# A change to a kernel

A Trainium2 kernel in raw Bass. Each change is traced through the code before it is run; then its result is given, and at the end why.

## The inputs

From the reference program:

~~~python
D_MODEL = 1024
BATCH = 1
SEQ = 1024
DEPTH = 2
DEC_BATCH = 8
DEC_SEQ = 1
PAST_LEN = 256
PAGE_SIZE = 128
N_LAYERS_A = DEPTH // 2
N_LAYERS_B = DEPTH - N_LAYERS_A
HEADS_A = 8
DK_A = 128
DV_A = 128
KEY_W_A = HEADS_A * DK_A
VAL_W_A = HEADS_A * DV_A
QKV_W_A = 2 * KEY_W_A + VAL_W_A
PROJ_W_A = QKV_W_A + VAL_W_A + 2 * HEADS_A
CONV_W = 4
GDN_CHUNK = 64
BRANCH_WINDOWS = (128, 512, 2048)
BRANCH_DILATIONS = (1, 4, 16)
N_BRANCH = 3
HEADS_B = 8
KV_HEADS_B = 2
GQA_B = HEADS_B // KV_HEADS_B
HEAD_DIM_B = 64
Q_W_B = N_BRANCH * HEADS_B * HEAD_DIM_B
KV_W_B = N_BRANCH * 2 * KV_HEADS_B * HEAD_DIM_B
OUT_W_B = HEADS_B * HEAD_DIM_B
Q_BLOCK = 128
D_FF = 4 * D_MODEL
EPS = 1e-6
kernel_name = 'yoco_gdn_dilated_alibi_decoder_step'
_drawn_inputs = setup_inputs
def setup_inputs(seed: int = 0) -> dict:
    key = jax.random.key(seed)
    ks = jax.random.split(key, 24)
    f32 = jnp.float32
    nrm = lambda k, shape, s: jax.random.normal(k, shape, f32) * s
    gain = lambda k, shape: 1.0 + 0.02 * jax.random.normal(k, shape, f32)
    dt = jnp.exp(jax.random.uniform(ks[5], (N_LAYERS_A, HEADS_A), f32, np.log(1e-3), np.log(1e-1)))
    return {
        'x_prompt': nrm(ks[0], (BATCH, SEQ, D_MODEL), 1.0),
        'x_sample': nrm(ks[1], (DEC_BATCH, DEC_SEQ, D_MODEL), 1.0),
        'state_a_rec': nrm(ks[2], (N_LAYERS_A, DEC_BATCH, HEADS_A, DK_A, DV_A), 0.1),
        'state_a_conv': nrm(ks[3], (N_LAYERS_A, DEC_BATCH, CONV_W - 1, QKV_W_A), 1.0),
        'cache_b0_kv': nrm(ks[4], (DEC_BATCH, min(BRANCH_WINDOWS[0], PAST_LEN), 2, KV_HEADS_B, HEAD_DIM_B), 1.0),
        'cache_b1_kv': nrm(ks[6], (DEC_BATCH, min(BRANCH_WINDOWS[1], PAST_LEN), 2, KV_HEADS_B, HEAD_DIM_B), 1.0),
        'cache_b2_kv': nrm(ks[7], (DEC_BATCH, min(BRANCH_WINDOWS[2], PAST_LEN), 2, KV_HEADS_B, HEAD_DIM_B), 1.0),
        'norm_mix': gain(ks[8], (DEPTH, D_MODEL)),
        'norm_mlp': gain(ks[9], (DEPTH, D_MODEL)),
        'w_in_a': nrm(ks[10], (N_LAYERS_A, D_MODEL, PROJ_W_A), D_MODEL ** -0.5),
        'conv_a': nrm(ks[11], (N_LAYERS_A, CONV_W, QKV_W_A), CONV_W ** -0.5),
        'a_log': jnp.log(jax.random.uniform(ks[12], (N_LAYERS_A, HEADS_A), f32, 1.0, 16.0)),
        'dt_bias': dt + jnp.log(-jnp.expm1(-dt)),
        'norm_o_a': gain(ks[13], (N_LAYERS_A, DV_A)),
        'w_out_a': nrm(ks[14], (N_LAYERS_A, VAL_W_A, D_MODEL), VAL_W_A ** -0.5),
        'norm_kv': gain(ks[15], (D_MODEL,)),
        'w_kv': nrm(ks[16], (D_MODEL, KV_W_B), D_MODEL ** -0.5),
        'w_q_b': nrm(ks[17], (N_LAYERS_B, D_MODEL, Q_W_B), D_MODEL ** -0.5),
        'w_o_b': nrm(ks[18], (N_LAYERS_B, OUT_W_B, D_MODEL), OUT_W_B ** -0.5),
        'w_up': nrm(ks[19], (DEPTH, D_MODEL, D_FF), D_MODEL ** -0.5),
        'w_down': nrm(ks[20], (DEPTH, D_FF, D_MODEL), D_FF ** -0.5),
        'norm_final': gain(ks[21], (D_MODEL,)),
    }
def setup_inputs(seed=0):
    import zlib
    import numpy as np
    out = dict(_drawn_inputs(seed))
    spreads = {}
    factors = {'norm_o_a': 4.694, 'norm_kv': 22.384, 'norm_final': 20.314, 'norm_mlp': 3.748}
    for name, (base, spread) in spreads.items():
        noise = np.random.default_rng([zlib.crc32(name.encode()), seed]).standard_normal(out[name].shape)
        drawn = base * np.exp(spread * noise) if base else spread * noise
        out[name] = __import__('jax').numpy.asarray(drawn.astype(out[name].dtype))
    for name, factor in factors.items():
        out[name] = (out[name] * factor).astype(out[name].dtype)
    return out
~~~

## The kernel

This version passes the check below. Parts that the changes do not touch are left out, as marked.

~~~python
from collections import namedtuple
from contextlib import ExitStack, contextmanager
import numpy as np
import concourse.bass as bass
from concourse import mybir
F32 = mybir.dt.float32
F32R = mybir.dt.float32r
BF16 = mybir.dt.bfloat16
ALU = mybir.AluOpType
ACT = mybir.ActivationFunctionType
AXX = mybir.AxisListType.X
P = 128
D_MODEL = 1024
SEQ = 1024
# ... lines 15 to 18 left out
KT = D_MODEL // P
CH = SEQ // P
HALF = 512
NT = SEQ + NS
CUTS = (0, 352, 704, NT)
THIRDS = [slice(CUTS[n], CUTS[n + 1]) for n in range(3)]
HD = 64
# ... lines 26 to 34 left out
UW = 4
# ... lines 36 to 66 left out
def tile_of(i):
    b, tile = 2 - i // 8, i % 8
    return b, tile, i % 2, 1 if b == 2 or (b == 1 and tile % 2 == 0) or tile == 0 else 2
# ... lines 70 to 78 left out
    def __init__(self, eng, sem, room=()):
        self.eng, self.sem = eng, sem
# ... lines 81 to 84 left out
    def value(self, name):
        n = self.n.get(name, self.first(name))
        assert n > 0, name
        return n if self.turn is None else n + self.turn * self.per.get(name, 0)
    def skip(self, name, n=1):
        self.n[name] = self.n.get(name, self.first(name)) + n
    def next(self, name, n=1):
        self.skip(name, n)
        return self.value(name)
    def add(self, name, n=1):
        self.skip(name, n)
        self.last = name
        return n
# ... lines 98 to 113 left out
def build(nc, t):
    ctx = ExitStack()
    made = {}
    def sem(name):
        if name not in made:
            made[name] = ctx.enter_context(nc.semaphore(name))
        return made[name]
    offset = [1152]
    def at(name, shape, dt, where=None, word=4):
        size = int(np.prod(shape[1:])) * word
        if where is None:
            place = offset[0]
            offset[0] += -(-size // 32) * 32
        else:
            place = where[0]
            where[0] += -(-size // 32) * 32
            assert where[0] <= where[1], (name, where)
        return nc.alloc_sbuf_tensor_at(name, list(shape), dt, offset=place)
# ... lines 132 to 147 left out
    region = offset[0]
    END = 229368
# ... lines 150 to 205 left out
    assert a[0] <= region + 4 * 3 * (NT + 4)
    slot_2 = 1152 + 2 * UW * HALF * 4
    first_sq = [at(f"first_sq{n}", [P, UW, SEQ], F32, [slot_2 + n * RING * UW * HALF * 4, END]) for n in range(2)]
    s_state = [at(f"s_state{n}", [P, HEADS // 2, NS, P], F32, [slot_2 + n * RING * UW * HALF * 4, END]) for n in range(2)]
    half = UW * NT * 4
    o_in = at("o_in", [P, UW, NT], F32, [x_start + KT * NT * 4, region])
    x_half = [at(f"x_half{n}", [P, UW, NT], F32, [x_start + n * KT * NT * 4 + half, region]) for n in range(2)]
    a = area()
    a[0] += KT * NT * 4
    u_hi = at("u_hi", [P, UW, NT], F32R, a)
    u_lo = at("u_lo", [P, UW, NT], F32R, a)
    relu = at("relu", [P, 352], F32, a)
    a = [region + 2 * KT * NT * 4 + 1408, END]
# ... lines 219 to 224 left out
    prob_t = at("prob_t", [P, 2, 8, P], F32, a)
    bias = at("bias", [P, 8, 2 * P], F32, a)
    o_out = at("o_out", [P, 2, OW], F32, a)
# ... lines 228 to 234 stand in the diff
    s_q = at("s_q", [P, 4 * BRANCH, NS], F32, a)
    dist = at("dist", [P, 3, P], F32, a)
    slopes = at("slopes", [P, BRANCH, 8], F32, a)
    stats = at("stats", [P, 3, 2, 8], F32, a)
    merge_stats = at("merge_stats", [P, 2, 2, 2, 8], F32, a)
    share = at("share", [P, 4, BRANCH, 8], F32, a)
    total = at("total", [P, 5, 8], F32, a)
# ... lines 242 to 249 stand in the diff
    part = at("part", [P, 2, 8 * HD], F32, area(region + 4 * CH * P))
    a = [x_start, region]
    x_b = at("x_b", [P, KT, NT], F32, a)
    u_hi_b = at("u_hi_b", [P, UW, NT], F32R, a)
    u_lo_b = at("u_lo_b", [P, UW, NT], F32R, a)
    a = area()
    x_hi_b = at("x_hi_b", [P, KT, NT], F32R, a)
    x_lo_b = at("x_lo_b", [P, KT, NT], F32R, a)
    layers = (Layer(x, x_hi, x_lo, u_hi, u_lo), Layer(x_b, x_hi_b, x_lo_b, u_hi_b, u_lo_b))
    a = [x_start, x_start + KT * NT * 4]
# ... lines 260 to 268 left out
    psum = ctx.enter_context(nc.psum_tensor("psum", [P, 8, HALF], F32))
# ... lines 270 to 272 left out
    halves = [slice(0, HALF), slice(HALF, SEQ)]
# ... lines 274 to 288 left out
    def hc(h):
        return slice(4 * h, 4 * h + 4)
# ... lines 291 to 316 left out
    def _(sp):
        L = Lane(sp, sem, room=["raw_free", "q_tile_free", "merge_free"])
# ... lines 319 to 343 left out
        def save_x(third):
            sp.wait_ge(sem("x_ready"), L.next("x_ready", KT))
            sp.dma_start(t["x_mid"][:, :, THIRDS[third]], x[:, :, THIRDS[third]]
            ).then_inc(sem("x_saved"), L.add("x_saved", 16))
# ... lines 348 to 354 stand in the diff
            third, tile = divmod(n, 4)
            d = DIL[b]
            sp.wait_ge(sem("product_free"), L.next("product_free"))
# ... lines 358 to 360 left out
        def load_query(i):
            b, tile, par, _ = tile_of(i)
# ... lines 363 to 366 left out
            sp.dma_start(q_tile[:, par], t["q"][:, 4 * b:4 * b + 4, tile * P:(tile + 1) * P]
            ).then_inc(sem(f"part{par}_landed"), L.add(f"part{par}_landed", 16))
        def load_merge(c):
            rows = slice(c * P, (c + 1) * P)
            sp.wait_ge(sem("merge_free"), L.next("merge_free"))
            sp.dma_start(merge[:, c % 2], t["att"][rows, :, 0:8 * HD]
            ).then_inc(sem(f"merge{c % 2}_landed"), L.add(f"merge{c % 2}_landed", 16))
            sp.dma_start(merge_stats[:, c % 2].rearrange("p b m s -> p b (m s)"), t["att"][rows, :, 8 * HD:]
            ).then_inc(sem(f"merge{c % 2}_landed"), L.add(f"merge{c % 2}_landed", 16))
        def attention_traffic():
            for part in range(2):
                weight(U_KVQ + 2, part)
            L.skip("x_ready", 4 * KT)
            for third in range(3):
# ... lines 381 to 387 stand in the diff
            for b in (2, 1):
                store_keys(b)
            for part in range(2):
# ... lines 391 to 445 left out
        for part in range(2):
# ... lines 447 to 466 left out
        for part in range(2):
# ... lines 468 to 483 left out
    def _(act):
        L = Lane(act, sem, room=["square_free"])
        lay = layers[0]
        def split_hi(unit, slot, parts=(0, 1)):
            for part in parts:
                act.wait_ge(sem(f"raw{part}_landed"), L.next(f"raw{part}_landed", 16))
                for k in range(2):
                    done = act.activation(w_hi[:, slot, 2 * part + k], w_raw[:, part, k], ACT.Copy,
                                          scale=gains[:, unit * UW + 2 * part + k:unit * UW + 2 * part + k + 1])
                done.then_inc(sem("weight_half_hi"), L.add("weight_half_hi"))
        def skip(*banks):
            for b in banks:
                L.skip(f"bank{b}_full"), L.skip(f"bank{b}_free")
# ... lines 497 to 504 left out
        def norm_root(third):
# ... lines 506 to 508 left out
            ).then_inc(sem("bank3_free"), L.add("bank3_free"))
# ... lines 510 to 550 left out
        for third, b in enumerate((6, 7, 5)):
            act.wait_ge(sem(f"bank{b}_full"), L.next(f"bank{b}_full"))
            act.activation(ab_feat[:, THIRDS[third]], psum[0:4 * HEADS, b, 0:width(third)], ACT.Copy
            ).then_inc(sem(f"bank{b}_free"), L.add(f"bank{b}_free"))
# ... lines 555 to 560 left out
        act.sem_inc(sem("bank4_free"), L.add("bank4_free"))
# ... lines 562 to 580 left out
        def tap0(head, n, cols):
            act.activation(conv_out(head, n)[:, cols], pre[:, n, cols], ACT.Copy,
                           scale=cw[:, head * 12 + n * 4:head * 12 + n * 4 + 1]
# ... lines 584 to 597 left out
        def front(head):
            last = head == HEADS - 1
            blk = blk_of(head)
            def keys(h):
                for c in range(4 * h, 4 * h + 4):
                    done = act.activation(k_tok[:, c], psum[:, 3 + h, (c % 4) * P:(c % 4 + 1) * P], ACT.Copy,
                                          scale=gt[:, 4, head * CH + c:head * CH + c + 1])
                done.then_inc(sem(f"bank{3 + h}_free"), L.add(f"bank{3 + h}_free"))
            for h in range(2):
                act.wait_ge(sem(f"bank{3 + h}_full"), L.next(f"bank{3 + h}_full"))
# ... lines 608 to 622 left out
            for h in range(2):
                L.skip(f"bank{6 + h}_full")
                act.wait_ge(sem(f"bank{6 + h}_free"), L.next(f"bank{6 + h}_free"))
# ... lines 626 to 637 left out
            for h, b in enumerate((4, 6)):
                act.wait_ge(sem(f"bank{b}_full"), L.next(f"bank{b}_full"))
                act.activation(v_conv[:, halves[h]], psum[:, b], ACT.Square
                ).then_inc(sem(f"bank{b}_free"), L.add(f"bank{b}_free"))
            act.wait_ge(sem("bank6_free"), L.value("bank6_free"))
            act.sem_inc(sem("q_squares_ready"), L.add("q_squares_ready"))
            act.wait_ge(sem("product_free"), L.next("product_free", 3))
        def samples_norms():
            act.wait_ge(sem("s_sums_full"), L.next("s_sums_full"))
            act.activation(s_u[:, 0:2], psum[:, 2, 0:2 * HEADS * NS].rearrange("p (k n) -> p k n", k=2), ACT.Sqrt,
                           bias=eps[:, 0:1]).then_inc(sem("s_norms_ready"), L.add("s_norms_ready"))
# ... lines 649 to 651 left out
        def levels(head):
            last = head == HEADS - 1
            for level in range(1, LEVELS + 1):
# ... lines 655 to 670 left out
                if level == 5:
                    act.activation(s_z[:, head], z_g[:, SEQ:NT], ACT.Copy).then_inc(sem("act_order"), L.add("act_order"))
# ... lines 673 to 689 left out
        def recurrence(head):
# ... lines 691 to 712 left out
                    act.wait_ge(sem("bank7_free"), L.next("bank7_free"))
# ... lines 714 to 720 left out
            act.wait_ge(sem("bank3_free"), L.value("bank3_free"))
            act.dma_start(t["p_rec"][:, head:head + 1], state[:].unsqueeze(1)
            ).then_inc(sem("state_stored"), L.add("state_stored", 16))
            act.wait_ge(sem("bank7_free"), L.next("bank7_free"))
# ... lines 725 to 788 left out
        def attention_layer():
# ... lines 790 to 798 left out
            def keep_values(b, h, bank):
                act.wait_ge(sem(f"bank{bank}_full"), L.next(f"bank{bank}_full"))
                act.activation(v_keys[:, b % 2, hc(h)], psum[:, bank].rearrange("p (c n) -> p c n", n=P), ACT.Copy
                ).then_inc(sem(f"bank{bank}_free"), L.add(f"bank{bank}_free"))
# ... lines 803 to 807 left out
            def turned(cur, hs):
                if cur[3] == 2:
                    act.wait_ge(sem("bank5_full"), L.next("bank5_full"))
                    act.activation(prob_t[:, 0, hc(hs)], psum[:, 5].rearrange("p (c n) -> p c n", n=P), ACT.Copy
                    ).then_inc(sem("bank5_free"), L.add("bank5_free"))
            def exps(step, nxt, hs):
# ... lines 814 to 820 stand in the diff
                                   bias=at_stats[:, 0, n:n + 1], accum_out=at_stats[:, 1, n:n + 1]
                    ).then_inc(sem("probs_ready"), L.add("probs_ready"))
            def store_outputs(cur):
                b, tile, par, _ = cur
# ... lines 825 to 827 left out
                for g in range(2):
                    rows = slice(g * HD, (g + 1) * HD)
                    if b == 1:
                        dst = t["att"][:, 0].rearrange("(n r) w -> n r w", r=4)[
                            par * P + g * HD:par * P + (g + 1) * HD, tile // 2:tile // 2 + 1]
                    else:
                        dst = t["att"][:, 1].rearrange("(n r) w -> n r w", r=16)[:, 2 * tile + g:2 * tile + g + 1]
                    act.dma_start(dst, o_out[rows, par].unsqueeze(1)
                    ).then_inc(sem(f"out{par}_stored"), L.add(f"out{par}_stored", 16))
# ... lines 837 to 839 left out
                act.wait_ge(sem("bank7_full"), L.next("bank7_full")), L.skip("bank7_full")
                act.activation(out_t[step > 16], psum[:, 7], ACT.Copy).then_inc(sem("bank7_free"), L.add("bank7_free"))
# ... lines 842 to 845 left out
            for step in range(STEPS):
                prev = tile_of(step - 2) if step > 1 else None
                cur = tile_of(step - 1) if 0 < step < 25 else None
                nxt = tile_of(step) if step < 24 else None
# ... lines 850 to 896 left out
    def _(pool):
        L = Lane(pool, sem)
# ... lines 899 to 914 left out
        for c in range(CH):
            par = c % 2
            big, sums = merge_stats[:, par, :, 0], merge_stats[:, par, :, 1]
            own = stats[:, (16 + c) % 3]
            pool.wait_ge(sem(f"merge{par}_landed"), L.next(f"merge{par}_landed", 32))
# ... lines 920 to 922 left out
            ).then_inc(sem("pool_order"), L.add("pool_order"))
            pool.tensor_tensor(share[:, 0, 1:3], o3(total[:, 1], 2), big, ALU.subtract
            ).then_inc(sem("pool_order"), L.add("pool_order"))
            pool.wait_ge(sem("pool_order"), L.value("pool_order"))
            pool.sem_inc(sem("share_args_ready"), L.add("share_args_ready"))
            pool.wait_ge(sem("shares_ready"), L.next("shares_ready"))
            pool.tensor_tensor(share[:, 2, 0], share[:, 1, 0], own[:, 1], ALU.mult
            ).then_inc(sem("pool_order"), L.add("pool_order"))
            pool.tensor_tensor(share[:, 2, 1:3], share[:, 1, 1:3], sums, ALU.mult).then_inc(sem("pool_order"), L.add("pool_order"))
            pool.wait_ge(sem("pool_order"), L.value("pool_order"))
            pool.tensor_tensor(total[:, 2], share[:, 2, 0], share[:, 2, 1], ALU.add).then_inc(sem("pool_order"), L.add("pool_order"))
            pool.wait_ge(sem("pool_order"), L.value("pool_order"))
            pool.tensor_tensor(total[:, 3], total[:, 2], share[:, 2, 2], ALU.add).then_inc(sem("total_ready"), L.add("total_ready"))
            pool.wait_ge(sem("weights_ready"), L.next("weights_ready"))
            pool.tensor_tensor(heads(part[:, 0]), heads(merge[:, par, 0]), by_head(share[:, 3, 1]), ALU.mult
            ).then_inc(sem("pool_order"), L.add("pool_order"))
            pool.tensor_tensor(heads(part[:, 1]), heads(merge[:, par, 1]), by_head(share[:, 3, 2]), ALU.mult
            ).then_inc(sem("merge_free"), L.add("merge_free"))
            pool.wait_ge(sem("pool_order"), L.value("pool_order"))
# ... lines 942 to 944 left out
    def _(dve):
        L = Lane(dve, sem, room=["out0_stored", "out1_stored", "head_output_stored", "state_stored"])
        v = dve
        lay = layers[0]
        for name, n in CREDIT.items():
            v.sem_inc(sem(name), n)
# ... lines 951 to 958 left out
        def skip(*banks):
            for b in banks:
                L.skip(f"bank{b}_full"), L.skip(f"bank{b}_free")
        def x_square(third, k):
            total = sq_sums[:, third % 2, 0:width(third)]
            one, two = (sq_part[:, n, 0:width(third)] for n in range(2))
            v.wait_ge(sem("square_ready"), L.next("square_ready"))
            if k == 1:
                v.tensor_tensor(total, one, two, ALU.add).then_inc(sem("square_free"), L.add("square_free", 2))
# ... lines 968 to 977 left out
        def norm_diagonal(third):
            rows = width(third) // 4
            v.wait_ge(sem("bank3_free"), L.next("bank3_free"))
            L.skip("bank3_full")
            v.reciprocal(rs_col[0:rows, third, 1], rs_col[0:rows, third, 0]).then_inc(sem("dve_order"), L.add("dve_order"))
# ... lines 983 to 986 left out
        def norm_scales(third):
            v.wait_ge(sem("bank4_full"), L.next("bank4_full"))
            v.tensor_copy(rs[:, THIRDS[third]], psum[:, 4, 0:width(third)]
            ).then_inc(sem("bank4_free"), L.add("bank4_free"))
# ... lines 991 to 1026 left out
        v.tensor_tensor(w_ab[:], w_ab[:], b3(g_ab[:], KT, 2 * HEADS), ALU.mult).then_inc(sem("dve_order"), L.add("dve_order"))
        v.wait_ge(sem(L.last), L.value(L.last))
        v.tensor_copy(w_ab_split[:, :, 0], w_ab[:]).then_inc(sem("dve_order"), L.add("dve_order"))
# ... lines 1030 to 1046 left out
        ).then_inc(sem("dve_order"), L.add("dve_order"))
# ... lines 1048 to 1050 left out
        for k in range(1, KT):
# ... lines 1052 to 1054 left out
                v.wait_ge(sem("dve_order"), L.value("dve_order"))
            mark = "sample_squares_ready" if k == KT - 1 else "dve_order"
            v.tensor_tensor(sq[:, 1], one, first_sq[k // UW][:, k % UW], ALU.add).then_inc(sem(mark), L.add(mark))
# ... lines 1058 to 1060 left out
        v.memset(pre[:, :, 0:3], 0.0).then_inc(sem("dve_order"), L.add("dve_order"))
        v.wait_ge(sem("bank4_free"), L.next("bank4_free"))
        L.skip("bank4_full")
        v.reciprocal(rs_tok[:, 1], rs_tok[:, 0]).then_inc(sem("dve_order"), L.add("dve_order"))
        v.wait_ge(sem("dve_order"), L.value("dve_order"))
        v.tensor_tensor(sq[:, 0].rearrange("p (c n) -> p c n", n=P), o3(ident[:], CH), b3(rs_tok[:, 1], CH), ALU.mult
        ).then_inc(sem("rs_wide_ready"), L.add("rs_wide_ready"))
        v.reciprocal(s_rs, s_rs).then_inc(sem("dve_order"), L.add("dve_order"))
        v.wait_ge(sem("dve_order"), L.value("dve_order"))
        skip(6, 7)
        v.wait_ge(sem("bank5_free"), L.next("bank5_free"))
        L.skip("bank5_full")
        v.tensor_tensor(s_ab[:], ab_feat[:, SEQ:], s_rs[0:4 * HEADS], ALU.mult).then_inc(sem("dve_order"), L.add("dve_order"))
        v.wait_ge(sem("dve_order"), L.value("dve_order"))
# ... lines 1075 to 1080 left out
        v.tensor_tensor(three[0], turned[:, 0], o3(rs_tok[:, 1], HEADS), ALU.mult).then_inc(sem("dve_order"), L.add("dve_order"))
        v.tensor_tensor(three[1], turned[:, 1], o3(rs_tok[:, 1], HEADS), ALU.mult
        ).then_inc(sem("bank5_free"), L.add("bank5_free"))
        v.wait_ge(sem("bank5_free"), L.value("bank5_free"))
        v.tensor_tensor(three[1], three[1], b3(dtb[:, 1], HEADS, CH), ALU.add).then_inc(sem("dve_order"), L.add("dve_order"))
        v.wait_ge(sem("bank5_full"), L.next("bank5_full"))
        wide = psum[:, 5, 0:P].rearrange("p (m h n) -> p m h n", m=2, n=NS)
        v.tensor_copy(s_three[0], wide[:, 0]).then_inc(sem("dve_order"), L.add("dve_order"))
        v.tensor_tensor(s_three[1], wide[:, 1], b3(dtb[:, 1], HEADS, NS), ALU.add
        ).then_inc(sem("bank5_free"), L.add("bank5_free"))
        v.wait_ge(sem("dve_order"), L.value("dve_order"))
        v.wait_ge(sem("bank5_free"), L.value("bank5_free"))
        v.scalar_tensor_tensor(ab[:, 2], ab[:, 1], -1.0, ab[:, 1], ALU.mult, ALU.max
        ).then_inc(sem("gate_args_ready"), L.add("gate_args_ready"))
        for h, b in enumerate((4, 7)):
            v.wait_ge(sem(f"bank{b}_full"), L.next(f"bank{b}_full"))
            v.tensor_copy(rs[:, halves[h]], psum[:, b]).then_inc(sem(f"bank{b}_free"), L.add(f"bank{b}_free"))
        v.wait_ge(sem("bank4_free"), L.value("bank4_free"))
        v.wait_ge(sem("bank7_free"), L.value("bank7_free"))
# ... lines 1100 to 1102 left out
        v.tensor_scalar(ab[:, 0], ab[:, 0], 1.0, None, ALU.add).then_inc(sem("dve_order"), L.add("dve_order"))
# ... lines 1104 to 1106 left out
        v.reciprocal(beta, ab[:, 0, 0:64]).then_inc(sem("dve_order"), L.add("dve_order"))
        v.reciprocal(s_gate[:, 0], s_three[0]).then_inc(sem("dve_order"), L.add("dve_order"))
        v.scalar_tensor_tensor(ab[:, 2], ab[:, 4], -1.0, ab[:, 3], ALU.add, ALU.subtract
        ).then_inc(sem("dve_order"), L.add("dve_order"))
        v.wait_ge(sem("softplus_log_ready"), L.next("softplus_log_ready"))
        v.wait_ge(sem(L.last), L.value(L.last))
        v.tensor_tensor(ab[:, 5], ab[:, 5], ab[:, 2], ALU.subtract).then_inc(sem("dve_order"), L.add("dve_order"))
        v.wait_ge(sem(L.last), L.value(L.last))
        v.scalar_tensor_tensor(ab[:, 5], ab[:, 1], 0.0, ab[:, 5], ALU.max, ALU.add
        ).then_inc(sem("dve_order"), L.add("dve_order"))
        v.wait_ge(sem(L.last), L.value(L.last))
        v.scalar_tensor_tensor(s_three[3], s_three[5], -1.0, b3(dtb[:, 0], HEADS, NS), ALU.mult, ALU.mult
        ).then_inc(sem("dve_order"), L.add("dve_order"))
# ... lines 1120 to 1125 left out
        v.tensor_copy(g_sum, psum[:, 4, 0:64]).then_inc(sem("bank4_free"), L.add("bank4_free"))
        v.wait_ge(sem("bank7_full"), L.next("bank7_full"))
        v.tensor_copy(e_last, psum[:, 7, 0:64]).then_inc(sem("bank7_free"), L.add("bank7_free"))
        v.wait_ge(sem("bank4_free"), L.value("bank4_free"))
        v.wait_ge(sem("bank7_free"), L.value("bank7_free"))
# ... lines 1131 to 1133 left out
        v.tensor_scalar(e_neg, e_pos, -1.0, None, ALU.mult).then_inc(sem("dve_order"), L.add("dve_order"))
        v.tensor_scalar(g_sum, g_sum, -1.0, None, ALU.mult).then_inc(sem("dve_order"), L.add("dve_order"))
        v.wait_ge(sem(L.last), L.value(L.last))
        v.tensor_copy(g_keep[:], ab[:, 3, 0:64]).then_inc(sem("dve_order"), L.add("dve_order"))
        v.wait_ge(sem(L.last), L.value(L.last))
        def tap(head, n, j, cols):
            out = conv_out(head, n)[:, cols]
            mark = "taps_ready" if j == 3 else "dve_order"
# ... lines 1142 to 1153 left out
            ).then_inc(sem("dve_order"), L.add("dve_order"))
# ... lines 1155 to 1161 left out
        def samples_squares():
            v.wait_ge(sem("s_silu_ready"), L.next("s_silu_ready"))
            for n in range(2):
                out = s_u[:, 2 + n].rearrange("p (h n) -> p h n", n=NS)
                mark = "s_squares_ready" if n else "dve_order"
# ... lines 1167 to 1169 left out
            v.reciprocal(s_u[:, 0:2], s_u[:, 0:2]).then_inc(sem("dve_order"), L.add("dve_order"))
# ... lines 1171 to 1173 left out
                v.tensor_tensor(out, raw, out, ALU.mult).then_inc(sem("dve_order"), L.add("dve_order"))
            v.wait_ge(sem(L.last), L.value(L.last))
            v.tensor_copy(s_u[:, 6:8].rearrange("p k n -> p (k n)").rearrange("p (b m n) -> p m b n", b=4, m=2),
                          s_u[:, 0:2].rearrange("p m (b n) -> p m b n", b=4)).then_inc(sem("dve_order"), L.add("dve_order"))
# ... lines 1178 to 1183 left out
            ).then_inc(sem("dve_order"), L.add("dve_order"))
            v.wait_ge(sem("dve_order"), L.value("dve_order"))
# ... lines 1186 to 1190 left out
            v.tensor_tensor(s_u[:, 3, cols], psum[:, 2, 16:32], gate(1)[:, cols], ALU.mult).then_inc(sem("dve_order"), L.add("dve_order"))
# ... lines 1192 to 1217 left out
        def samples_update(u):
# ... lines 1219 to 1225 left out
            mark = "s_state_ready" if h else "s_half_ready"
# ... lines 1227 to 1273 left out
        def front(head):
# ... lines 1275 to 1277 left out
            hs = slice(head * CH, (head + 1) * CH)
# ... lines 1279 to 1281 left out
            for h in range(2):
                v.wait_ge(sem("k_squares_ready"), L.next("k_squares_ready"))
                mark = "k_sums_ready" if h else "dve_order"
# ... lines 1285 to 1291 left out
            for h in range(2):
                v.wait_ge(sem(f"bank{6 + h}_full"), L.next(f"bank{6 + h}_full"))
                v.tensor_tensor(dec[:, hc(h)], psum[:, 6 + h].rearrange(four, n=P), o3(msk[:], 4), ALU.min
                ).then_inc(sem(f"bank{6 + h}_free"), L.add(f"bank{6 + h}_free"))
# ... lines 1296 to 1310 left out
            for p, b in enumerate((3, 6, 4, 5)):
                v.wait_ge(sem(f"bank{b}_full"), L.next(f"bank{b}_full"))
                both = psum[:, b].rearrange("p (c m n) -> p m c n", m=2, n=P)
                two = slice(2 * p, 2 * p + 2)
# ... lines 1315 to 1317 left out
                ).then_inc(sem(f"bank{b}_free"), L.add(f"bank{b}_free"))
# ... lines 1319 to 1324 left out
            def values(h, b):
                v.wait_ge(sem(f"bank{b}_full"), L.next(f"bank{b}_full"))
                v.tensor_tensor(v_tok[:, hc(h)], psum[:, b].rearrange(four, n=P), b3(col[:, 2, hc(h)], 4), ALU.mult
                ).then_inc(sem(f"bank{b}_free"), L.add(f"bank{b}_free"))
# ... lines 1329 to 1407 left out
        def recurrence(head):
            last = head == HEADS - 1
            nxt = head + 1
# ... lines 1411 to 1447 left out
            for c in range(CH):
# ... lines 1449 to 1451 left out
                ).then_inc(sem("bank4_free"), L.add("bank4_free"))
# ... lines 1453 to 1455 left out
                ).then_inc(sem("bank5_free"), L.add("bank5_free"))
# ... lines 1457 to 1459 left out
                ).then_inc(sem("bank3_free"), L.add("bank3_free"))
# ... lines 1461 to 1575 left out
        def attention_layer():
# ... lines 1577 to 1580 left out
            def take(b, tiles, tile, third, n, bank, wide=False):
                d = DIL[b]
                w = prompt_width(third)
                def by_class(ap):
                    return ap.rearrange("p (r i) -> p i r", r=d)[:, prompt(third, d)]
                src = psum[:, bank, 0:w].rearrange("p (i r) -> p i r", r=d)
                scale = rs[:, prompt(third)].rearrange("p (i r) -> p i r", r=d)
# ... lines 1588 to 1597 stand in the diff
                    v.scalar_tensor_tensor(by_class(q_wide[:, tile]), src, HD ** -0.5, scale, ALU.mult, ALU.mult
                    ).then_inc(sem(mark), L.add(mark))
                else:
                    if stored[n % 2]:
                        v.wait_ge(sem(f"q{n % 2}_stored"), L.next(f"q{n % 2}_stored", 16))
                    stored[n % 2] = 1
                    v.scalar_tensor_tensor(q_stage[:, n % 2, 0:w].rearrange("p (r i) -> p i r", r=d), src, HD ** -0.5,
                                           scale, ALU.mult, ALU.mult).then_inc(sem(mark), L.add(mark))
# ... lines 1606 to 1611 left out
            def kv_ready():
                v.wait_ge(sem("dve_order"), L.value("dve_order"))
                v.wait_ge(sem("product_free"), L.value("product_free"))
                v.sem_inc(sem("kv_ready"), L.add("kv_ready"))
            for n in range(12):
                stage_begin(n)
                if n in (1, 6):
                    split_lo(U_KVQ + 2 + (n == 6), 2 + (n == 6))
# ... lines 1620 to 1629 stand in the diff
                if n in (1, 6):
                    split_lo(U_KVQ + 4 + (n == 6), (n == 6) * 1)
                third, tile = divmod(n, 4)
                take(2, 4, tile, third, n, TAKES[n % 6], True)
            def bias_of(b):
                v.wait_ge(sem(L.last), L.value(L.last))
                for kt, which in (((0, 0), (1, 1)) if b < 2 else ((1, 2),)):
                    v.tensor_tensor(bias[:, :, kt * P:(kt + 1) * P], o3(dist[:, which], 8), b3(slopes[:, b], 8),
                                         ALU.mult).then_inc(sem("dve_order"), L.add("dve_order"))
# ... lines 1639 to 1658 stand in the diff
                v.wait_ge(sem("bank6_full"), L.next("bank6_full"))
                v.tensor_copy(prob_t[:, 1, hc(hs)], psum[:, 6].rearrange("p (c n) -> p c n", n=P)
                ).then_inc(sem("bank6_free"), L.add("bank6_free"))
            def outputs(step, prev):
                par = prev[2]
                v.wait_ge(sem(f"out{par}_stored"), L.next(f"out{par}_stored", 32))
                v.tensor_copy(o_out[:, par, 8 * HD:], stats[:, (step - 2) % 3].rearrange("p m s -> p (m s)")
# ... lines 1666 to 1668 left out
                v.tensor_copy(o_out[:, par, 0:8 * HD], psum[:, 7]).then_inc(sem("out_taken"), L.add("out_taken"))
            def chunk_maxima(c):
                par = c % 2
                big = merge_stats[:, par, :, 0]
                v.wait_ge(sem(f"merge{par}_landed"), L.next(f"merge{par}_landed", 32))
# ... lines 1674 to 1692 left out
            def merge_low(c):
                toks = slice(c * P, (c + 1) * P)
                v.wait_ge(sem("merge_hi_ready"), L.next("merge_hi_ready"))
                v.tensor_tensor(u_lo_b[:, :, toks], psum[:, 0].rearrange("p (c n) -> p c n", n=P), f(u_hi_b[:, :, toks]),
                                ALU.subtract).then_inc(sem("bank0_free"), L.add("bank0_free"))
# ... lines 1698 to 1723 left out
            def samples_outputs():
# ... lines 1725 to 1731 left out
                v.sem_inc(sem("decode_done"), L.add("decode_done"))
# ... lines 1733 to 1753 left out
            for step in range(STEPS):
                prev = tile_of(step - 2) if step > 1 else None
                cur = tile_of(step - 1) if 0 < step < 25 else None
                nxt = tile_of(step) if step < 24 else None
# ... lines 1758 to 1822 left out
    def _(pe):
        L = Lane(pe, sem, room=["product_free", "out_taken"] + [f"bank{b}_free" for b in range(8)])
# ... lines 1825 to 1850 left out
        def transposes(bank, pairs, began=None):
            pe.wait_ge(sem(f"bank{bank}_free"), L.next(f"bank{bank}_free"))
# ... lines 1853 to 1859 left out
            done.then_inc(sem(f"bank{bank}_full"), L.add(f"bank{bank}_full"))
        def norm_sums(third):
            rows = width(third) // 4
            pe.wait_ge(sem("square_free"), L.next("square_free", KT))
            pe.wait_ge(sem("bank3_free"), L.next("bank3_free"))
# ... lines 1865 to 1868 left out
        def norm_wide(third):
            rows = width(third) // 4
            pe.wait_ge(sem("rs_wide_ready"), L.next("rs_wide_ready"))
            pe.wait_ge(sem("bank4_free"), L.next("bank4_free"))
# ... lines 1873 to 1900 left out
        def dense(head, first, last):
            for m in range(first, last):
# ... lines 1903 to 1909 left out
                if k == 0 and bank > 2:
                    L.skip("product_free")
                    pe.wait_ge(sem(f"bank{bank}_free"), L.next(f"bank{bank}_free"))
# ... lines 1913 to 1919 left out
        for b in (6, 7, 5):
            pe.wait_ge(sem(f"bank{b}_free"), L.next(f"bank{b}_free"))
        pe.wait_ge(sem("w_ab_ready"), L.next("w_ab_ready"))
        for k in range(KT):
# ... lines 1924 to 1928 left out
            for third, b in enumerate((6, 7, 5)):
# ... lines 1930 to 1932 left out
                if k == KT - 1:
                    done.then_inc(sem(f"bank{b}_full"), L.add(f"bank{b}_full"))
# ... lines 1935 to 1938 left out
        pe.wait_ge(sem("bank4_free"), L.next("bank4_free"))
# ... lines 1940 to 1945 left out
        for b in (6, 7):
            pe.wait_ge(sem(f"bank{b}_free"), L.next(f"bank{b}_free"))
            L.skip(f"bank{b}_free", -1)
        pe.wait_ge(sem("bank5_free"), L.next("bank5_free"))
# ... lines 1950 to 2008 left out
        def front(head):
# ... lines 2010 to 2012 left out
            def scores(p, b):
                pe.wait_ge(sem(f"bank{b}_free"), L.next(f"bank{b}_free"))
                for c in (2 * p, 2 * p + 1):
                    lo = (c % 2) * 2 * P
                    mm(psum[:, b, lo:lo + P], chunk(k, c), chunk(k, c), start=True, stop=True)
                    done = mm(psum[:, b, lo + P:lo + 2 * P], chunk(k, c), chunk(q, c), start=True, stop=True)
                done.then_inc(sem(f"bank{b}_full"), L.add(f"bank{b}_full"))
# ... lines 2020 to 2023 left out
            for h in range(2):
                pe.wait_ge(sem(f"bank{6 + h}_free"), L.next(f"bank{6 + h}_free"))
# ... lines 2026 to 2029 left out
                done.then_inc(sem(f"bank{6 + h}_full"), L.add(f"bank{6 + h}_full"))
# ... lines 2031 to 2071 left out
        def quads(bank, at_col, lhs, rhs):
            for p in range(CH // 2):
                cols = slice(at_col + p * HD, at_col + (p + 1) * HD)
                for r, rows in enumerate((top, bottom)):
                    for c, out in enumerate((top, bottom)):
                        done = mm(psum[out, bank + r, cols], lhs[rows, c, p], rhs(rows, c, p), start=True, stop=True,
                                  tile_position=(r * HD, c * HD))
# ... lines 2079 to 2089 left out
        def last_corner():
            for c in range(CH):
                done = mm(psum[top, 6, c * HD:(c + 1) * HD], corner[:, c], inv_t[bottom, c, HD:P], start=True, stop=True,
                          tile_position=(HD, 0))
# ... lines 2094 to 2144 left out
        def recurrence(head):
# ... lines 2146 to 2156 left out
            for c in range(CH):
# ... lines 2158 to 2160 left out
                for b, lhs in ((4, k), (6, q)):
                    pe.wait_ge(sem(f"bank{b}_free"), L.next(f"bank{b}_free"))
                    mm(psum[:, b, 0:P], lhs[:, toks], state[:], start=True, stop=True
                    ).then_inc(sem(f"bank{b}_full"), L.add(f"bank{b}_full"))
# ... lines 2165 to 2169 left out
                pe.wait_ge(sem("bank5_free"), L.next("bank5_free"))
# ... lines 2171 to 2174 left out
                pe.wait_ge(sem("bank3_free"), L.next("bank3_free"))
# ... lines 2176 to 2239 left out
        def attention_layer():
# ... lines 2241 to 2280 left out
            def output_step(m):
# ... lines 2282 to 2284 left out
                if k == 0:
# ... lines 2286 to 2291 left out
                    if tile == 0:
                        pe.wait_ge(sem("bank0_free"), 1 + (3, 6, 8)[third])
# ... lines 2294 to 2300 left out
                done = mm(out, wlo, u_hi_b[:, k, cols], start=False, stop=k == UW - 1)
                if k == UW - 1:
                    done.then_inc(sem("product_full"), L.add("product_full"))
            def scores(nxt, hs):
# ... lines 2305 to 2320 stand in the diff
                for kt in range(2 - nk, 2):
                    transposes(5 + kt, [prob[:, par, n, kt * P:(kt + 1) * P] for n in range(4 * hs, 4 * hs + 4)],
                               began if kt == 1 else None)
            def apply(cur):
                b, tile, par, nk = cur
                for kt in range(2 - nk, 2):
                    pe.wait_ge(sem(f"bank{5 + kt}_free"), L.next(f"bank{5 + kt}_free")), L.skip(f"bank{5 + kt}_free", -1)
                pe.wait_ge(sem("out_taken"), L.next("out_taken"))
                for kt in range(2 - nk, 2):
                    turned = prob_t[:, kt].rearrange("p (j g) c -> p g j c", g=2)
                    for g in range(2):
                        rows = slice(g * HD, (g + 1) * HD)
                        done = mm(psum[rows, 7].rearrange("p (j c) -> p j c", j=4), v_keys[:, b % 2, tile + kt - 1, rows],
                                  turned[:, g], start=kt == 2 - nk, stop=kt == 1, tile_position=(0, g * HD))
# ... lines 2335 to 2348 left out
            def samples_scores():
                pe.wait_ge(sem("s_keys_ready"), L.next("s_keys_ready", 9))
                pe.wait_ge(sem("bank1_free"), L.next("bank1_free"))
                for n in range(NS):
                    rows, lo = slice(n % 4 * 32, n % 4 * 32 + 32), n // 4 * 256
# ... lines 2354 to 2371 left out
            for step in range(STEPS):
                cur = tile_of(step - 1) if 0 < step < 25 else None
                nxt = tile_of(step) if step < 24 else None
# ... lines 2375 to 2398 left out
                if step < 23:
                    scores(tile_of(step + 1), 0)
# ... lines 2401 to 2409 left out
            for m in range(output_done(3 * STEPS), 96):
                if m == 40:
                    for free in ("bank6_free", "out_taken"):
                        pe.wait_ge(sem(free), L.next(free)), L.skip(free, -1)
# ... lines 2414 to 2421 stand in the diff
        mlp(True)
        attention_layer()
        mlp(False)
# ... lines 2425 to 2428 left out
def pack(i):
# ... lines 2430 to 2476 left out
    def keys(kv):
# ... lines 2478 to 2539 left out
~~~

## The check

Each version is built for the chip and then run in the instruction-level simulator with its race detector on. The run must end, and the outputs must be finite and agree with the reference within bounds. A version can fail by a data race, a semaphore race, a deadlock, NaN or inf, wrong values, a read of memory that it has not written, or a refusal by the build. The simulator fills memory that was never written with NaN and refuses most reads of bytes that still belong to an earlier tile.

## Change 1, to the kernel above

~~~diff
--- before.py
+++ after.py
@@ -228,7 +228,8 @@
     q_tile = at("q_tile", [P, 2, 4, P], F32, a)
     assert a[0] <= region + KT * NT * 4
     a = area(region + KT * NT * 4)
-    k_mask = at("k_mask", [P, 2, 2, SEQ], F32, a)
+    k_feat = at("k_feat", [P, 2, SEQ], F32, a)
+    merge = at("merge", [P, 2, 2, 8 * HD], F32, a)
     v_feat = at("v_feat", [P, 2, SEQ], F32, a)
     q_stage = at("q_stage", [P, 2, CUTS[1]], F32, a)
     s_kv = at("s_kv", [P, 2 * BRANCH, NS], F32, a)
@@ -242,8 +243,6 @@
     prob = at("prob", [P, 2, 8, 2 * P], F32, [(END - 4 * 2 * 8 * 2 * P) // 32 * 32, END])
     assert a[0] <= (END - 4 * 2 * 8 * 2 * P) // 32 * 32
     q_wide = at("q_wide", [P, 4, SEQ], F32, [(END - 4 * 2 * 8 * 2 * P) // 32 * 32, END])
-    a = [region + KT * NT * 4 + 4 * 2 * SEQ, END]
-    merge = at("merge", [P, 2, 2, 8 * HD], F32, a)
     a = [region + KT * NT * 4 + 4 * (2 * 2 * SEQ + SEQ), END]
     merged = at("merged", [P, 2, 8 * HD], F32, a)
     out_t = [v_feat[:, n, 0:4 * P] for n in (1, 0)]
@@ -348,7 +347,7 @@
         def store_keys(b):
             for g in range(2):
                 rows = slice(g * HD, (g + 1) * HD)
-                sp.dma_start(t["p_k"][rows, b], k_mask[rows, b % 2, g]
+                sp.dma_start(t["p_k"][rows, b], k_feat[rows, b % 2]
                 ).then_inc(sem("kv_stored"), L.add("kv_stored", 16))
             sp.dma_start(t["p_v"][:, b], v_feat[:, b % 2]).then_inc(sem("kv_stored"), L.add("kv_stored", 16))
         def store_query(b, n):
@@ -381,7 +380,7 @@
                 save_x(third)
             for part in range(2):
                 weight(U_KVQ + 3, part)
-            sp.wait_ge(sem("k_zeroed"), L.next("k_zeroed"))
+            sp.wait_ge(sem("k_begun"), L.next("k_begun"))
             for dst, name in ((dist, "dist"), (slopes, "slopes")):
                 sp.dma_start(dst[:], t[name]).then_inc(sem("small_landed"), L.add("small_landed", 16))
             sp.wait_ge(sem("kv_ready"), L.next("kv_ready"))
@@ -814,7 +813,6 @@
                 _, _, par, nk = nxt
                 at_stats = stats[:, step % 3]
                 cols = slice((2 - nk) * P, 2 * P)
-                skip(*((3, 4) if nk == 2 else (3 + hs,)))
                 act.wait_ge(sem("max_ready"), L.next("max_ready"))
                 for n in range(4 * hs, 4 * hs + 4):
                     act.activation(prob[:, par, n, cols], prob[:, par, n, cols], ACT.Exp,
@@ -1588,10 +1586,7 @@
                 mark = "dve_order" if third == 2 else "product_free"
                 v.wait_ge(sem("product_full"), L.next("product_full"))
                 if tiles == 2 and tile == 0:
-                    for g in range(2):
-                        rows = slice(g * HD, (g + 1) * HD)
-                        done = v.tensor_tensor(by_class(k_mask[rows, b % 2, g]), src[rows], scale[rows], ALU.mult)
-                        done.then_inc(sem(mark if g else "dve_order"), L.add(mark if g else "dve_order"))
+                    v.tensor_tensor(by_class(k_feat[:, b % 2]), src, scale, ALU.mult).then_inc(sem(mark), L.add(mark))
                 elif tiles == 2:
                     v.tensor_tensor(by_class(v_feat[:, b % 2]), src, scale, ALU.mult).then_inc(sem(mark), L.add(mark))
                 elif wide:
@@ -1620,10 +1615,8 @@
                 third, tile = divmod(n, 4)
                 take(2 - tile // 2, 2, tile % 2, third, n, TAKES[n % 6])
                 if n == 0:
-                    for g in range(2):
-                        v.memset(k_mask[(1 - g) * HD:(2 - g) * HD, :, g], 0.0).then_inc(sem("dve_order"), L.add("dve_order"))
                     v.wait_ge(sem(L.last), L.value(L.last))
-                    v.sem_inc(sem("k_zeroed"), L.add("k_zeroed"))
+                    v.sem_inc(sem("k_begun"), L.add("k_begun"))
             kv_ready()
             skip(3, 4, 3, 4)
             for n in range(12):
@@ -1639,20 +1632,16 @@
                 v.wait_ge(sem(L.last), L.value(L.last))
             def biased(nxt, hs):
                 _, _, par, nk = nxt
-                if nk == 1:
-                    v.wait_ge(sem(f"bank{3 + hs}_full"), L.next(f"bank{3 + hs}_full"))
-                    v.tensor_tensor(prob[:, par, hc(hs), P:2 * P], psum[:, 3 + hs].rearrange("p (n c) -> p n c", n=4),
-                                    bias[:, hc(hs), P:2 * P], ALU.add).then_inc(sem(f"bank{3 + hs}_free"), L.add(f"bank{3 + hs}_free"))
-                    return
-                for j in (2 * hs, 2 * hs + 1):
-                    v.wait_ge(sem(f"bank{3 + j % 2}_full"), L.next(f"bank{3 + j % 2}_full"))
-                    two = slice(2 * j, 2 * j + 2)
-                    v.tensor_tensor(prob[:, par, two], psum[:, 3 + j % 2].rearrange("p (g c) -> p g c", g=2),
-                                    bias[:, two], ALU.add).then_inc(sem(f"bank{3 + j % 2}_free"), L.add(f"bank{3 + j % 2}_free"))
+                cols = slice((2 - nk) * P, 2 * P)
+                def by_group(ap):
+                    return ap.rearrange("p (j g) c -> p g j c", g=2)
+                v.wait_ge(sem("scores_full"), L.next("scores_full"))
+                v.tensor_tensor(by_group(prob[:, par, hc(hs), cols]),
+                                psum[:, 3:5, 0:2 * nk * P].rearrange("p g (j c) -> p g j c", j=2),
+                                by_group(bias[:, hc(hs), cols]), ALU.add).then_inc(sem("scores_free"), L.add("scores_free"))
             def maxima(step, nxt, hs):
                 _, _, par, nk = nxt
-                for j in range(2):
-                    v.wait_ge(sem(f"bank{3 + j}_free"), L.value(f"bank{3 + j}_free"))
+                v.wait_ge(sem("scores_free"), L.value("scores_free"))
                 v.tensor_reduce(stats[:, step % 3, 0, hc(hs)], prob[:, par, hc(hs), (2 - nk) * P:2 * P], AXX, ALU.max,
                                 negate=True).then_inc(sem("max_ready"), L.add("max_ready"))
             def turned(hs):
@@ -2305,16 +2294,21 @@
                 b, tile, par, nk = nxt
                 if hs == 0:
                     pe.wait_ge(sem(f"part{par}_landed"), L.next(f"part{par}_landed", 16))
-                keys = k_mask[:, b % 2, :, (tile + 1 - nk) * P:(tile + 1) * P]
+                cols = slice((tile + 1 - nk) * P, (tile + 1) * P)
+                if nxt == tile_of(0) and hs == 0:
+                    for free in ("bank3_free", "bank4_free"):
+                        pe.wait_ge(sem(free), L.next(free)), L.skip(free, -1)
+                else:
+                    pe.wait_ge(sem("scores_free"), L.next("scores_free"))
                 for j in (2 * hs, 2 * hs + 1):
-                    bank = hs if nk == 1 else j % 2
-                    if nk == 2 or j % 2 == 0:
-                        pe.wait_ge(sem(f"bank{3 + bank}_free"), L.next(f"bank{3 + bank}_free"))
-                    lo = (j % 2) * 2 * P if nk == 1 else 0
-                    done = mm(psum[:, 3 + bank, lo:lo + 2 * nk * P].rearrange("p (g c) -> p g c", g=2), q_tile[:, par, j], keys,
-                              start=True, stop=True)
-                    if nk == 2 or j % 2:
-                        done.then_inc(sem(f"bank{3 + bank}_full"), L.add(f"bank{3 + bank}_full"))
+                    lo = j % 2 * nk * P
+                    for g in range(2):
+                        rows = slice(g * HD, (g + 1) * HD)
+                        for h in range(2):
+                            part = slice(h * HD, (h + 1) * HD)
+                            done = mm(psum[part, 3 + g, lo:lo + nk * P], q_tile[rows, par, j, part], k_feat[rows, b % 2, cols],
+                                      start=True, stop=True, tile_position=(g * HD, h * HD))
+                done.then_inc(sem("scores_full"), L.add("scores_full"))
             def turn(cur, hs, began):
                 _, _, par, nk = cur
                 pe.wait_ge(sem("probs_ready"), L.next("probs_ready", 4))
@@ -2414,8 +2408,9 @@
                 if m == 44:
                     merge_turn(CH - 1)
                 if m == 48:
-                    for free in ("bank5_free", "bank0_free", "bank3_free", "bank4_free"):
+                    for free in ("bank5_free", "bank0_free"):
                         pe.wait_ge(sem(free), L.next(free)), L.skip(free, -1)
+                    pe.wait_ge(sem("scores_free"), L.next("scores_free"))
                 output_step(m)
                 if m % UW == UW - 1:
                     stage_end(*divmod(m // UW, 8))
~~~

### Trace

1. The diff, in order.
   - Allocation: `k_mask` [P,2,2,SEQ] becomes `k_feat` [P,2,SEQ] followed by `merge`; the old `merge` lines go.
   - `store_keys`: the source becomes `k_feat[rows, b % 2]`.
   - SP: `k_zeroed` is renamed `k_begun`.
   - ACT `exps`: the bank 3/4 `skip` goes.
   - DVE `take`: one full-height key write replaces two half writes.
   - DVE n == 0: the memsets go; the wait and `k_begun` increment stay.
   - `biased`/`maxima`: one add over banks 3 and 4, using `scores_full`/`scores_free`.
   - PE `scores`: 64x64 tiled matmuls into bank 3+g.
   - PE at m == 48: `scores_free` replaces `bank3_free` and `bank4_free`.

2. Bytes per partition. `k_mask` took 2*2*1024*4 = 16384. `k_feat` takes 8192 and `merge` 2*2*512*4 = 8192, 16384 together. Thus `v_feat` and everything after it keep their offsets. Old `merge` stood at region + KT*NT*4 + 4*2*SEQ, which is +8192, exactly where it stands now. It formerly lay over `k_mask[:, 1]`; now it overlaps no keys. `merged` is at +4*(2*2*SEQ+SEQ) = +20480, still the second half of `v_feat`. Space and overlays are no worse.

3. Who writes `k_feat` before it is read? `take` with `tiles == 2 and tile == 0` writes `by_class(k_feat[:, b % 2])` for thirds 0 to 2 over all 128 partitions. The former writes put feature rows g*64..g*64+63 into slab g at those same rows, so one slab now holds the same features. `store_keys` reads 64 rows by SEQ, the old shape, behind the retained `kv_ready` wait. The mask zeros are needed only where K spans both groups; step 6 tests that.

4. Waits lost with the memsets. `L.last` after `take` at n = 0 (third 0) is now `product_free`, because `mark` is `product_free`. The retained `v.wait_ge(sem(L.last), L.value(L.last))` therefore waits for that key write. Does the DVE lane hold a usable count of that semaphore? `kv_ready()` takes the same `L.value("product_free")`, so the name is tracked there. SP then loads `dist` and `slopes`, whose places did not move. The DVE increment still follows the n = 0 product, so the loads are no earlier relative to earlier DVE work than a completed key write. The memset bytes themselves are needed by nobody, and `merge` is filled by DMA under `merge{par}_landed` before its readers.

5. Counts. PE calls `scores` 24*2 = 48 times. The first, `tile_of(0)` = (2,0,0,1) with hs 0, waits for banks 3 and 4 and undoes its count with `skip(free, -1)`. Tuple (2,0,0,1) occurs once among the 24. Call 2 waits `scores_free` >= 1, call 25 waits 24, call 48 waits 47. At m == 48 the next value is 48, the last `biased`. `scores_free` is not in `CREDIT` and DVE is its only printed incrementer, so no credit shifts these numbers. `scores_full` runs 1 to 48, one increment per call and one DVE wait each.

6. Matmul operands. For hs = 0, j = 0 and 1; for hs = 1, j = 2 and 3. lhsT `q_tile[rows, par, j, part]` is 64x64 and rhs `k_feat[rows, b % 2, cols]` is 64 by nk*128. Both start at partition g*64, and the output starts at h*64, matching `tile_position=(g*HD, h*HD)`. K covers only group g, so the removed zeros contribute nothing. With nk = 2, `lo` is 0 or 256 and N is 256, ending at 512: one bank. With nk = 1, columns 0:256 are written.

7. Do two row tiles write one bank together? Row tile g writes only bank 3+g, so g = 0 and g = 1 never share. The two column tiles of one g use disjoint partitions of one bank; the Trainium skill's PSUM page permits that and forbids only different row tiles. `start=True` for j = 1 clears bits, not j = 0's data, and every product is complete in one matmul. No sum is lost.

8. Is one increment on the last matmul enough? The Trainium skill's TensorE page states that matmuls complete in program order and that an increment on the last tile is sound. The last is j odd, g = 1, h = 1, so all eight are covered.

9. DVE layout. Head n = 2j+g. `psum[:, 3:5, 0:2*nk*P]` as (g, j, c) has bank = g and column = j*nk*P + c, agreeing with `lo = j % 2 * nk * P`. `by_group` turns four heads (j g) into (g, j) for `prob` and `bias`. For nk = 1, `cols` = 128:256 on both SBUF operands. Each has three free dimensions; one input is PSUM, the other SBUF. The later steps of the PSUM operand stay inside the partition, bank 4 following bank 3 by 2 KiB. Every column read was written by step 6.

10. Is a cycle possible? `scores(t,1)` waits for `biased(t,0)`, and `scores(t+1,0)` for `biased(t,1)`. With nk = 2 the old code had exactly these edges, since both halves used both banks. The change extends them to nk = 1 tiles. `biased(t,0)` needs only `scores(t,0)`, already issued. The step loops' full call orders are left out; the printed lines show no reverse edge. The earlier bank 4 wait at the first call is for ACT's `keep_values`, which uses transposes already counted on the PE lane.

11. Bank 3/4 books. PE no longer adds `bank3_full`, DVE no longer takes it or adds `bank3_free`, and ACT no longer skips it. All three lanes drop the same counts, 24 tiles' worth, so later values agree. Whether a left-out line uses bank 3 or 4 between scores is not shown.

12. `maxima` waits `scores_free` at the value just added, closing the DVE read-after-write on `prob`. ACT's `Exp` still waits `max_ready`. Bank 3 and 4 reuse is closed by step 5: PE writes only after the add that reads both banks completes. For b = 0 the rewrite of `k_feat[:, 0]` follows `product_full`, as the old write to `k_mask[:, 0]` did.

13. Weighing: no fault emerged on the printed lines. The riskiest new access is the paired write of banks 3 and 4 by tiled matmuls; `psum[part, 3 + g, ...]` keeps row tiles in separate banks and `pe.wait_ge(sem("scores_free"), L.next("scores_free"))` holds off reuse. What remains is a left-out use of these banks. The forecast is that it passes.

Verdict before the run: it passes the check (chance of passing: 84 in 100).

### Result

The version passed the check. It also gave the right result on a Trainium2 chip.

## Why change 1 passed

A near version failed with a data race:

~~~text
RaceCondition: Single-core race (core 0)
READ(merge_143) without proper synchronization with prior op WRITE(v_feat_131) which is Activation instruction #1243, but this READ is only synchronized with Activation instructions through #1240.
Prior Instruction I-2698 : ACT Activation wait:S[bank7_full]>=124 out=[dt.float32@v_feat_131_set:[[2048, 128], [1, 512]]] in=[dt.float32@psum_set+3584:[[4096, 128], [1, 512]], 0, 1, 0] func=ActivationFunctionType.Copy  update:S[bank7_free]++1
[cut]
~~~

From that version to this one:

~~~diff
--- before.py
+++ after.py
@@ -230,4 +230,5 @@
     a = area(region + KT * NT * 4)
     k_feat = at("k_feat", [P, 2, SEQ], F32, a)
+    merge = at("merge", [P, 2, 2, 8 * HD], F32, a)
     v_feat = at("v_feat", [P, 2, SEQ], F32, a)
     q_stage = at("q_stage", [P, 2, CUTS[1]], F32, a)
@@ -243,6 +244,4 @@
     assert a[0] <= (END - 4 * 2 * 8 * 2 * P) // 32 * 32
     q_wide = at("q_wide", [P, 4, SEQ], F32, [(END - 4 * 2 * 8 * 2 * P) // 32 * 32, END])
-    a = [region + KT * NT * 4 + 4 * 2 * SEQ, END]
-    merge = at("merge", [P, 2, 2, 8 * HD], F32, a)
     a = [region + KT * NT * 4 + 4 * (2 * 2 * SEQ + SEQ), END]
     merged = at("merged", [P, 2, 8 * HD], F32, a)
~~~

It could most easily have broken in the allocation. Halving the keys frees 8192 bytes per partition, so anything allocated after them could slide under a buffer placed by an absolute offset. The added `merge = at("merge", [P, 2, 2, 8 * HD], F32, a)`, directly after `k_feat`, takes exactly those bytes: 8192 + 8192 = 16384, the old size of `k_mask`. So `v_feat` stays at +16384 and `merge` at +8192, its old place.

The near version kept `a = [region + KT * NT * 4 + 4 * 2 * SEQ, END]` for `merge`, and `v_feat` directly after `k_feat`. Both then began at +8192 and covered the same 8192 bytes. Its message shows this: I-2698 copies bank 7 (`psum_set+3584` is 7 * 512) into the start of `v_feat`, which is `out_t[True]`, and a READ of `merge` is ordered only through Activation #1240, not #1243. That target is `merge[:, 0, 0]`; the reader is likely one of the merge operations.

Before the change, `merge` lay over `k_mask[:, 1]`, apart from `v_feat`. The deciding rule, that a read needs ordering after a prior write of shared bytes, comes from the message; the overlap comes from the code. For the scores, `psum[part, 3 + g, ...]` gives each row tile its own bank, which meets the PSUM page's rule that different row tiles may not access the same bank at the same time.

The trace in hindsight. The forecast was right. Step 2 decided it: its byte sum shows `v_feat` and `merge` keep separate places, though it does not name the `out_t` writes that would race. Steps 5 to 9 close the tiled scores. Recounted: 48 score calls, the last waiting for 47, and 48 at `m == 48`.

Step 4 on `L.last`, step 10 on call order and on what the first bank wait is for, step 11 on other uses of banks 3 and 4, and step 12 on the `b = 0` rewrite of `k_feat` rest partly on left-out lines. The simulator pass settles those doubts for the checker; the chip gave the right result too.

To carry over. When a buffer in a sequential allocation shrinks, recompute the offset of every later buffer against overlays placed at fixed byte offsets, and check which engines still touch any bytes that now coincide.
